# A change to a kernel

A Trainium2 kernel in Tile. Each change is traced through the code before it is run; then its result is given, and at the end why.

## The inputs

From the reference program:

~~~python
D_MODEL = 1024
BATCH = 1
SEQ = 512
DEPTH = 2
HEAD_DIM = 64
N_HEADS_A = D_MODEL // HEAD_DIM
WIDTH_A = N_HEADS_A * HEAD_DIM
N_Q_HEADS_B = D_MODEL // HEAD_DIM
N_KV_HEADS_B = 4
GROUP_B = N_Q_HEADS_B // N_KV_HEADS_B
WIDTH_B = N_Q_HEADS_B * HEAD_DIM
KV_WIDTH_B = N_KV_HEADS_B * HEAD_DIM
WINDOW = 128
Q_BLOCK = 128
ROT_DIM = HEAD_DIM // 4
ROPE_THETA = 500000.0
EPS = 1e-6
N_A_LAYERS = DEPTH // 2
N_B_LAYERS = DEPTH - N_A_LAYERS
DEPTH_2 = 1
D_MIX = D_MODEL
HG_HEADS = 4
HG_DK = 128
HG_DV = 128
HG_WIDTH = HG_HEADS * HG_DV
HG_CHUNK = 64
SA_HEADS = 4
SA_HEAD_DIM = 64
SA_WIDTH = SA_HEADS * SA_HEAD_DIM
IDX_HEADS = 8
IDX_DIM = 32
IDX_TOPK_MAX = 256
IDX_TOPK_DIV = 4
CV_WIDTH = D_MIX - HG_WIDTH - SA_WIDTH
CV_WIDTH_FILTER = 31
D_FF = 4 * D_MODEL
N_MOD = 6
NEG_BIG = -1e30
TINY = 1e-30
D_IN = sum(IN_SIZES)
_drawn_inputs = setup_inputs
def setup_inputs(seed=0):
    out = dict(first_inputs(seed))
    for name, value in second_inputs(seed + 1).items():
        if name != "x":
            out[name + "_2"] = value
    return out
def setup_inputs(seed=0):
    import zlib
    import numpy as np
    out = dict(_drawn_inputs(seed))
    spreads = {}
    factors = {'norm_a_g': 7.429,
     'b_forget': 4.405,
     'qnorm_a_g': 8.0,
     'knorm_a_g': 8.0,
     'kv_norm_g': 8.0,
     'knorm_b_g': 8.0,
     'norm_b_g': 8.0,
     'qnorm_b_g': 8.0,
     'sinks': 64.0,
     'norm_mix_w_2': 31.368,
     'hg_onorm_w_2': 64.0,
     'cv_b_2': 200.0,
     'cv_ln_w_2': 200.0,
     'cv_ln_b_2': 200.0,
     'ada_b_2': 7.212,
     'norm_mlp_w_2': 8.0,
     'cv_w_2': 12.502,
     'mlp_w1_2': 7.846,
     'mlp_w2_2': 7.245}
    for name, (base, spread) in spreads.items():
        noise = np.random.default_rng([zlib.crc32(name.encode()), seed]).standard_normal(out[name].shape)
        drawn = base * np.exp(spread * noise) if base else spread * noise
        out[name] = __import__('jax').numpy.asarray(drawn.astype(out[name].dtype))
    for name, factor in factors.items():
        out[name] = (out[name] * factor).astype(out[name].dtype)
    return out
~~~

## The kernel

This version passes the check below. Parts that the changes do not touch are left out, as marked.

~~~python
from contextlib import ExitStack
import numpy as np
import concourse.bass as bass
import concourse.tile as tile
from concourse import mybir
from concourse._compat import with_exitstack
F32 = mybir.dt.float32
F32R = mybir.dt.float32r
BF16 = mybir.dt.bfloat16
U8 = mybir.dt.uint8
I32 = mybir.dt.int32
AF = mybir.ActivationFunctionType
ALU = mybir.AluOpType
AX = mybir.AxisListType
PSUM = bass.MemoryType.PSUM
DRAM = bass.MemoryType.DRAM
EPS = 1e-6
BIG = 1e30
NEG_BIG = -1e30
TINY = 1e-30
MAGIC = 12582912.0
COLS = {}
# ... lines 23 to 27 left out
NCOLS = _n
ROWS = {}
# ... lines 30 to 34 left out
NROWS = _n
CONST = {}
_n = 0
for _name, _w in (("ident", 128), ("causal", 128), ("band", 256), ("lev", 896)):
    CONST[_name] = (_n, _w)
    _n += _w
NCONST = _n
def _two_pi_parts():
    rest, parts = 2 * np.pi, []
    for _ in range(4):
        e = np.floor(np.log2(rest))
        c = np.floor(rest / 2.0 ** (e - 11)) * 2.0 ** (e - 11)
        parts.append(float(c))
        rest -= c
    return parts
@with_exitstack
def decoder_kernel(ctx: ExitStack, tc: tile.TileContext, a: dict, out: bass.AP, upto="all"):
    nc = tc.nc
    te, ve, ac, gp, sy = nc.tensor, nc.vector, nc.scalar, nc.gpsimd, nc.sync
    const = ctx.enter_context(tc.tile_pool(name="const", bufs=1))
    s8 = ctx.enter_context(tc.tile_pool(name="s8", bufs=10))
    wpool = ctx.enter_context(tc.tile_pool(name="wpool", bufs=1))
    work = ctx.enter_context(tc.tile_pool(name="work", bufs=1))
    small = ctx.enter_context(tc.tile_pool(name="small", bufs=1))
    psum = ctx.enter_context(tc.tile_pool(name="psum", bufs=1, space=PSUM))
    dram = ctx.enter_context(tc.tile_pool(name="dram", bufs=1, space=DRAM))
    def S8(shape, dt, name):
        return s8.tile(shape, dt, name=name, tag="s8")
    def W2(name, shape=(128, 512), dt=F32, tag="w2"):
        return work.tile(list(shape), dt, name=name, tag=tag, bufs={"w2": 8, "pt": 3}[tag])
    def S4(shape, name, dt=F32):
        return work.tile(list(shape), dt, name=name, tag="s4", bufs=7)
    def U4(name):
        return S4([128, 1024], name)
    def after(i, dep):
        tc.add_manual_dep(i.ins, dep.ins.name, mybir.DependencyInfo(mybir.DependencyClass.NoSync,
                          mybir.DependencyReason.DATA), reason="not before it is needed")
    def R4(name):
        return work.tile([128, 1024], F32, name=name, tag="r4", bufs=3)
    def SM(w, name):
        return small.tile([128, w], F32, name=name, tag=f"sm{w}", bufs=12 if w <= 8 else 6)
    def PM(name, shape=(128, 512), tag="mm"):
        return psum.tile(list(shape), F32, name=name, tag=tag, bufs={"mm": 3, "ss": 2, "tt": 2, "oo": 1}[tag])
    def ts(eng, o, i, s1, op0, s2=None, op1=None, **kw):
        if op1 is None:
            eng.tensor_scalar(o, i, s1, None, op0=op0, **kw)
        else:
            eng.tensor_scalar(o, i, s1, s2, op0=op0, op1=op1, **kw)
    def tt(eng, o, x, y, op):
        eng.tensor_tensor(o, x, y, op=op)
    def stt(o, x, s, y, op0, op1, **kw):
        ve.scalar_tensor_tensor(o, x, s, y, op0=op0, op1=op1, **kw)
    cst = const.tile([128, 512], F32, name="cst")
    sy.dma_start(cst, a["const"][:, 0:512])
    cols = const.tile([128, NCOLS], F32, name="cols")
    sy.dma_start(cols, a["cols"])
    for _c in ("qga", "qgb"):
        _o = COLS[_c][0]
        ve.tensor_scalar(cols[:, _o:_o + 1], cols[:, _o:_o + 1], -0.125, None, op0=ALU.mult)
    ident = cst[:, 0:128]
    causal = cst[:, 128:256]
    band = cst[:, 256:512]
    def col(name, j=0, n=1):
        o = COLS[name][0]
        return cols[:, o + j:o + j + n]
    def row_dma(dst, name, j=0, n=None):
        o, w = ROWS[name]
        n = w if n is None else n
        src = a["rows"][0:1, o + j:o + j + n]
        sy.dma_start(dst, src.to_broadcast([128, n]))
    rsm = const.tile([128, 88], F32, name="rsm")
    row_dma(rsm[:, 0:16], "sink")
    row_dma(rsm[:, 16:80], "ropeg")
    row_dma(rsm[:, 80:88], "freq")
    pos_i = const.tile([128, 4], I32, name="pos_i")
    sy.dma_start(pos_i, a["pos"])
    identb = const.tile([128, 128], BF16, name="identb")
    ve.tensor_copy(identb, ident)
    causb = const.tile([128, 128], BF16, name="causb")
    ve.tensor_copy(causb, causal)
    mhalf = const.tile([128, 16], F32, name="mhalf")
    gp.memset(mhalf, -0.5)
    ones1 = const.tile([128, 1], F32, name="ones1")
    gp.memset(ones1, 1.0)
    reset = const.tile([128, 512], F32, name="reset")
    gp.memset(reset, 1.0)
    gp.memset(reset.rearrange("p (c t) -> p c t", t=64)[:, :, 0:1], 0.0)
    def rstd(ss, w, n, name):
        m = SM(w, name + "m")
        ts(ve, m, ss, 1.0 / n, ALU.mult, EPS, ALU.add)
        r = SM(w, name + "r")
        tt(gp, r, m, mhalf[:, 0:w], ALU.pow)
        return r
    ropes = {}
    def rope_tables():
        pf = SM(4, "pf")
        ve.tensor_copy(pf, pos_i)
        ang = SM(32, "ang")
        tt(ve, ang.rearrange("p (t j) -> p t j", j=8), pf[:, :, None].to_broadcast([128, 4, 8]),
           rsm[:, None, 80:88].to_broadcast([128, 4, 8]), ALU.mult)
        n = SM(32, "n")
        ts(ve, n, ang, 1.0 / (2 * np.pi), ALU.mult, MAGIC, ALU.add)
        ts(ve, n, n, MAGIC, ALU.subtract)
        nh = SM(32, "nh")
        ts(ve, nh, n, 1.0 / 2048, ALU.mult, MAGIC, ALU.add)
        ts(ve, nh, nh, MAGIC, ALU.subtract, 2048.0, ALU.mult)
        nl = SM(32, "nl")
        tt(ve, nl, n, nh, ALU.subtract)
        r = ang
        for c in _two_pi_parts():
            for part in (nh, nl):
                r2 = SM(32, "rr")
                stt(r2, part, -c, r, ALU.mult, ALU.add)
                r = r2
        lim = 3.1415925
        rs = SM(32, "rs")
        ts(ve, rs, r, lim, ALU.min, -lim, ALU.max)
        rc = SM(32, "rc")
        ts(ve, rc, r, float(np.pi / 2), ALU.add)
        m = SM(32, "mm_")
        ts(ve, m, rc, float(np.pi), ALU.is_gt)
        rc2 = SM(32, "rc2")
        stt(rc2, m, float(-2 * np.pi), rc, ALU.mult, ALU.add)
        rc3 = SM(32, "rc3")
        ts(ve, rc3, rc2, lim, ALU.min, -lim, ALU.max)
        sn = SM(32, "sn")
        ac.activation(sn, rs, AF.Sin)
        cs = SM(32, "cs")
        ac.activation(cs, rc3, AF.Sin)
        sn3 = sn.rearrange("p (t j) -> p t j", j=8)
        cs3 = cs.rearrange("p (t j) -> p t j", j=8)
        for w, nm in ((0, "q"), (1, "k")):
            g1 = rsm[:, None, 16 + 32 * w:24 + 32 * w].to_broadcast([128, 4, 8])
            g2 = rsm[:, None, 24 + 32 * w:32 + 32 * w].to_broadcast([128, 4, 8])
            tab = const.tile([128, 4, 2, 2, 8], F32, name="rope" + nm)
            tt(ve, tab[:, :, 0, 0], cs3, g1, ALU.mult)
            tt(ve, tab[:, :, 0, 1], sn3, g1, ALU.mult)
            tt(ve, tab[:, :, 1, 1], cs3, g2, ALU.mult)
            stt(tab[:, :, 1, 0], sn3, -1.0, g2, ALU.mult, ALU.mult)
            ropes[nm] = tab
    rope_tables()
    def load_group(src, c=512, g=None, lo=ve):
        res = []
        for half in range(2):
            for q in range(2):
                r = wpool.tile([128, 2, c], F32, name="raw", tag="raw", bufs=2)
                sy.dma_start(r, src[:, 4 * half + 2 * q:4 * half + 2 * q + 2, :])
                wh = wpool.tile([128, 2, c], F32R, name="wh", tag="wh", bufs=5)
                wl = wpool.tile([128, 2, c], F32R, name="wl", tag="wl", bufs=5)
                if g is None:
                    ac.activation(wh, r, AF.Copy)
                    tt(lo, wl, r, wh.bitcast(F32), ALU.subtract)
                else:
                    for k in range(2):
                        kk = 4 * half + 2 * q + k
                        ac.activation(wh[:, k], r[:, k], AF.Identity, scale=g[:, kk:kk + 1])
                        stt(wl[:, k], r[:, k], g[:, kk:kk + 1], wh[:, k].bitcast(F32), ALU.mult, ALU.subtract)
                res.append((wh, wl))
        return res
    def mm3(o, pairs):
        n = len(pairs)
        for i, ((lh, ll), (rh, rl)) in enumerate(pairs):
            te.matmul(o, lh, rh, start=i == 0, stop=False)
            te.matmul(o, lh, rl, start=False, stop=False)
            te.matmul(o, ll, rh, start=False, stop=i == n - 1)
    def gemm_t(xt, w, tb, o):
        xh, xl = xt
        mm3(o, [((xh[k // 4][:, k % 4, tb * 128:tb * 128 + 128], xl[k // 4][:, k % 4, tb * 128:tb * 128 + 128]),
                 (w[k // 2][0][:, k % 2], w[k // 2][1][:, k % 2])) for k in range(8)])
    def gemm_w(xt, w, c0, m, o):
        xh, xl = xt
        mm3(o, [((w[k // 2][0][:, k % 2, c0:c0 + m], w[k // 2][1][:, k % 2, c0:c0 + m]),
                 (xh[k // 4][:, k % 4], xl[k // 4][:, k % 4])) for k in range(8)])
    def new_xt(name):
        return ([S8([128, 4, 512], F32R, name + f"h{i}") for i in range(2)],
                [S8([128, 4, 512], F32R, name + f"l{i}") for i in range(2)])
    def split_ps(xh, xl, ps):
        ac.activation(xh, ps, AF.Copy)
        tt(ve, xl, ps, xh.bitcast(F32), ALU.subtract)
    def to_xt(xt, u, tb):
        for q in range(2):
            pt = PM("pt", (128, 4, 128), "tt")
            for k in range(4):
                te.transpose(pt[:, k], u[:, (4 * q + k) * 128:(4 * q + k + 1) * 128], ident)
            split_ps(xt[0][q][:, :, tb * 128:tb * 128 + 128], xt[1][q][:, :, tb * 128:tb * 128 + 128], pt)
    def norm_r(h, u, name):
        ss = SM(1, name + "s")
        ac.activation(u, h, AF.Square, accum_out=ss)
        return rstd(ss, 1, 1024, name)
    mod = const.tile([128, 48], F32, name="mod")
    ada = {"j": 0}
    def ada_step(n=1):
        if ada["j"] == 0:
            crow = U4("crow")
            row_dma(crow, "c")
            cact = R4("cact")
            ac.activation(cact, crow, AF.Tanh, scale=0.5)
            stt(cact, cact, 1.0, crow, ALU.add, ALU.mult)
            ts(ve, cact, cact, 0.5, ALU.mult)
            ada["c"] = cact
        for j in range(ada["j"], min(48, ada["j"] + n)):
            w = R4("adaw")
            sy.dma_start(w, a["ada"][j])
            ve.tensor_tensor_reduce(w, w, ada["c"], 1.0, 0.0, op0=ALU.mult, op1=ALU.add, accum_out=mod[:, j:j + 1])
            ada["j"] = j + 1
    hd = {}
    for nm in ("a", "b", "c"):
        hd[nm] = dram.tile([128, 4, 1024], F32, name="hd" + nm)
    cd = dram.tile([16, 512], F32, name="cd")
    nag = R4("nag")
    row_dma(nag, "nag")
    xta = new_xt("xa")
    for tb in range(4):
        xx = U4("xx")
        sy.dma_start(xx, a["x"][tb])
        u = U4("u")
        r = norm_r(xx, u, "na")
        stt(u, xx, r, nag, ALU.mult, ALU.mult)
        to_xt(xta, u, tb)
    wf = load_group(a["wf"], 16)
    pf_ = PM("pf_")
    gemm_w(xta, wf, 0, 16, pf_[0:16])
    z = W2("z")
    ac.activation(z[0:16], pf_[0:16], AF.Identity, bias=col("bf")[0:16])
    ab = W2("ab")
    ac.activation(ab[0:16], z[0:16], AF.Abs)
    uu = W2("uu")
    ac.activation(uu[0:16], ab[0:16], AF.Exp, scale=-1.0)
    dd = W2("dd")
    ts(ve, dd[0:16], uu[0:16], 2.0, ALU.add)
    ve.reciprocal(dd[0:16], dd[0:16])
    sA = W2("sA")
    tt(ve, sA[0:16], uu[0:16], dd[0:16], ALU.mult)
    sq_ = W2("sq_")
    tt(ve, sq_[0:16], sA[0:16], sA[0:16], ALU.mult)
    pq = W2("pq")
    ts(ve, pq[0:16], sq_[0:16], 1.0 / 17, ALU.mult)
    for c in (15, 13, 11, 9, 7, 5, 3):
        stt(pq[0:16], pq[0:16], 1.0 / c, sq_[0:16], ALU.add, ALU.mult)
    stt(pq[0:16], pq[0:16], 1.0, sA[0:16], ALU.add, ALU.mult)
    ts(ve, pq[0:16], pq[0:16], 2.0, ALU.mult)
    stt(z[0:16], z[0:16], 0.0, pq[0:16], ALU.min, ALU.subtract)
    cc = W2("cc")
    ve.tensor_tensor_scan(cc[0:16], ones1[0:16].to_broadcast([16, 512]), z[0:16], 0.0, op0=ALU.mult, op1=ALU.add)
    ac.dma_start(cd, cc[0:16])
    def headnorm(ps, nh, name):
        sq = W2("sq")
        ac.activation(sq[:, :nh * 64], ps, AF.Square)
        ss = SM(8, name + "s")
        ve.tensor_reduce(ss[:, :nh], sq[:, :nh * 64].rearrange("p (h d) -> p h d", d=64), axis=AX.X, op=ALU.add)
        m = SM(8, name + "m")
        ts(ve, m[:, :nh], ss[:, :nh], 1.0 / 64, ALU.mult, EPS, ALU.add)
        r = SM(8, name + "r")
        tt(gp, r[:, :nh], m[:, :nh], mhalf[:, :nh], ALU.pow)
        qn = W2("qn")
        tt(ve, qn[:, :nh * 64].rearrange("p (h d) -> p h d", d=64), ps.rearrange("p (h d) -> p h d", d=64),
           r[:, :nh, None].to_broadcast([128, nh, 64]), ALU.mult)
        return qn
    def qk_group(xt, w, gcol, dst):
        for tb in range(4):
            ps = PM("psq")
            gemm_t(xt, w, tb, ps)
            qn = headnorm(ps, 8, "hn")
            ada_step()
            pt = PM("pt", (128, 4, 128), "tt")
            for p in range(4):
                te.transpose(pt[:, p], qn[:, p * 128:(p + 1) * 128], ident)
            ac.activation(dst[:, :, tb * 128:(tb + 1) * 128], pt, AF.Identity, scale=gcol)
    def v_group(xt, w, dst, c=512):
        for tb in range(4):
            ps = PM("psv")
            gemm_t(xt, w, tb, ps[:, :c])
            ac.activation(dst[:, tb], ps[:, :c], AF.Copy)
            ada_step()
    def prob(S, pos_row, n, init, nm, l, name):
        Sp = W2("Sp")
        ve.tensor_tensor_reduce(Sp[:, :n], S, pos_row, 1.0, init, op0=ALU.add, op1=ALU.min, accum_out=nm)
        P = W2("P")
        ac.activation(P[:, :n], Sp[:, :n], AF.Exp, bias=nm, scale=-1.0, accum_out=l)
        return P
    def normalise(P, l):
        rl = SM(1, "rl")
        ve.reciprocal(rl, l)
        gp.tensor_scalar(P, P, rl, 1.0, op0=ALU.mult, op1=ALU.mult)
    cnt = [0]
    def evac(o, i):
        cnt[0] += 1
        if cnt[0] % 2:
            ac.activation(o, i, AF.Copy)
        else:
            ve.tensor_copy(o, i)
    def fox_pair(qT, kT, v, p, pos_of, O):
        for i in range(4):
            n = 128 * (i + 1)
            PT = []
            for s in range(2):
                S = PM("S", tag="ss")
                pos_row, tri = pos_of(s, i)
                te.matmul(S[:, :n], qT[64 * s:64 * s + 64, p, i * 128:i * 128 + 128],
                          kT[64 * s:64 * s + 64, p, 0:n], start=True, stop=not tri)
                if tri:
                    te.matmul(S[:, n - 128:n], identb, causb, start=False, stop=True)
                nm, l = SM(1, "nm"), SM(1, "l")
                P = prob(S[:, :n], pos_row, n, 3e38, nm, l, "fx")
                normalise(P[:, :n], l)
                pt = PM("ptp", (128, 4, 128), "tt")
                for j in range(i + 1):
                    te.transpose(pt[:, j], P[:, j * 128:(j + 1) * 128], ident)
                T = W2("PT", (128, 4, 128), tag="pt")
                evac(T[:, :i + 1], pt[:, :i + 1])
                PT.append(T)
            for j in range(i + 1):
                for s in range(2):
                    te.matmul(O[64 * s:64 * s + 64, i * 128:(i + 1) * 128],
                              v[:, j, (2 * p + s) * 64:(2 * p + s + 1) * 64], PT[s][:, j],
                              start=j == 0, stop=j == i)
    def gate_unit(xt, w, c0):
        ps = PM("psg")
        gemm_w(xt, w, c0, 128, ps)
        t = W2("tg")
        ac.activation(t, ps, AF.Tanh, scale=0.5)
        y = W2("yg")
        return y, ve.scalar_tensor_tensor(y, t, 1.0, ps, op0=ALU.add, op1=ALU.mult)
    def finish_og(xt, k, o_ap, y):
        og = W2("og")
        stt(og, o_ap, 0.5, y, ALU.mult, ALU.mult)
        xh, xl = xt[0][k // 4][:, k % 4], xt[1][k // 4][:, k % 4]
        gp.tensor_scalar(xh, og, 1.0, 0.0, op0=ALU.mult, op1=ALU.add)
        tt(ve, xl, og, xh.bitcast(F32), ALU.subtract)
    xto = ([None, None], [None, None])
    osb = {}
    def gates(xt, wsrc, half, og, o_of, g=None):
        wg = load_group(wsrc, g=g)
        og[0][half] = S8([128, 4, 512], F32R, "ogh")
        og[1][half] = S8([128, 4, 512], F32R, "ogl")
        for m in range(4):
            y, last = gate_unit(xt, wg, 128 * m)
            ada_step()
            finish_og(og, 4 * half + m, o_of(m), y)
        return last
    for half in range(2):
        wq = load_group(a["wa"][3 * half])
        qT = S8([128, 4, 512], F32, "qT")
        qk_group(xta, wq, col("qga"), qT)
        wk = load_group(a["wa"][3 * half + 1])
        kT = S8([128, 4, 512], F32, "kT")
        qk_group(xta, wk, col("kga"), kT)
        wv = load_group(a["wa"][3 * half + 2])
        v = S8([128, 4, 512], F32, "v")
        v_group(xta, wv, v)
        for p in range(4):
            ck = S4([128, 2, 512], "ck")
            for s in range(2):
                h = 8 * half + 2 * p + s
                ac.dma_start(ck[:, s], cd[h:h + 1, :].to_broadcast([128, 512]))
            O = PM("O", tag="oo")
            fox_pair(qT, kT, v, p, lambda s, i: (ck[:, s, :128 * (i + 1)], True), O)
            if p % 2 == 0:
                osb[half, p // 2] = S4([128, 2, 512], "osb")
            ac.activation(osb[half, p // 2][:, p % 2], O, AF.Copy)
    for half in range(2):
        lastg = gates(xta, a["wa"][6 + half], half, xto, lambda m: osb[half, m // 2][:, m % 2])
    def residual(xt, wname, src, dst, late, gcast=None, then=None):
        hs = [S8([128, 2, 1024], F32, "hres") for _ in range(2)]
        for i in range(2):
            for j in range(2):
                after(sy.dma_start(hs[i][:, j], src(2 * i + j)), late)
        for cg in range(2):
            w = load_group(a[wname][cg])
            for tb in range(4):
                ps = PM("pso")
                gemm_t(xt, w, tb, ps)
                hv = hs[tb // 2][:, tb % 2, cg * 512:(cg + 1) * 512]
                if gcast is None:
                    tt(ve, hv, ps, hv, ALU.add)
                else:
                    t = W2("gm")
                    tt(ve, t, ps, gcast[:, cg * 512:(cg + 1) * 512], ALU.mult)
                    tt(gp, hv, t, hv, ALU.add)
                if cg == 1:
                    if dst is not None:
                        ac.dma_start(dst[:, tb], hs[tb // 2][:, tb % 2])
                    then(tb, hs[tb // 2][:, tb % 2])
    xtb = new_xt("xb")
    def after_a(tb, h):
        if upto == "A":
            sy.dma_start(out[tb], h)
            return
        u = U4("ub")
        r = norm_r(h, u, "nb")
        ts(ve, u, h, r, ALU.mult)
        to_xt(xtb, u, tb)
    residual(xto, "woa", lambda tb: a["x"][tb], hd["a"], lastg, then=after_a)
    if upto == "A":
        return
    def rope(qn, nh, tab):
        q4 = qn[:, :nh * 64].rearrange("p (h d) -> p h d", d=64)
        U = W2("ropeu", (128, 8, 2, 8))
        V = W2("ropev", (128, 8, 2, 8))
        for x0, t, o in ((0, 0, U), (8, 1, V)):
            tt(gp, o[:, :nh], q4[:, :, None, x0:x0 + 8].to_broadcast([128, nh, 2, 8]),
               tab[:, None, t].to_broadcast([128, nh, 2, 8]), ALU.mult)
        tt(gp, q4[:, :, 0:16], U[:, :nh].rearrange("p h a b -> p h (a b)"),
           V[:, :nh].rearrange("p h a b -> p h (a b)"), ALU.add)
    kvT = S8([128, 2, 2, 512], F32, "kvT")
    kTb = kvT[:, 0]
    vb = kvT[:, 1].rearrange("p m (t c) -> p (m t) c", c=256)
    wkv = load_group(a["wkv"], g=col("kvg", 0, 8))
    for tb in range(4):
        ps = PM("pskv")
        gemm_t(xtb, wkv, tb, ps)
        kn = headnorm(ps[:, 0:256], 4, "hk")
        ac.activation(vb[:, tb], ps[:, 256:512], AF.Copy)
        rope(kn, 4, ropes["k"][:, tb])
        pt = PM("pt", (128, 4, 128), "tt")
        for m in range(2):
            te.transpose(pt[:, m], kn[:, m * 128:(m + 1) * 128], ident)
        ac.activation(kTb[:, :, tb * 128:(tb + 1) * 128], pt[:, :2], AF.Identity, scale=col("kgb"))
    nsink = const.tile([128, 16], F32, name="nsink")
    ts(ve, nsink, rsm[:, 0:16], -1.0, ALU.mult)
    nbg = col("nbg", 0, 8)
    xto = ([None, None], [None, None])
    OT = {}
    for m in range(2):
        wq = load_group(a["wb"][m], g=nbg)
        qT = S8([128, 4, 512], F32, "qTb")
        for tb in range(4):
            ps = PM("psq")
            gemm_t(xtb, wq, tb, ps)
            qn = headnorm(ps, 8, "hn")
            rope(qn, 8, ropes["q"][:, tb])
            pt = PM("pt", (128, 4, 128), "tt")
            for p in range(4):
                te.transpose(pt[:, p], qn[:, p * 128:(p + 1) * 128], ident)
            ac.activation(qT[:, :, tb * 128:(tb + 1) * 128], pt, AF.Identity, scale=col("qgb"))
        for i in range(2):
            OT[m, i] = S4([128, 2, 512], "OT")
        for n in range(4):
            k0, nk = (0, 128) if n == 0 else ((n - 1) * 128, 256)
            nm, l = SM(8, "nm8"), SM(8, "l8")
            Ps = [S4([128, 4, 256], "Pb") for _ in range(2)]
            for s in range(2):
                for i2 in range(2):
                    S = PM("S", (128, 2, 256), tag="ss")
                    for ii in range(2):
                        i = 2 * i2 + ii
                        te.matmul(S[:, ii, :nk], qT[64 * s:64 * s + 64, i, n * 128:n * 128 + 128],
                                  kTb[64 * s:64 * s + 64, m, k0:k0 + nk], start=True, stop=True)
                    for ii in range(2):
                        i = 2 * i2 + ii
                        j = s * 4 + i
                        Sp = W2("Spb")
                        ve.tensor_tensor_reduce(Sp[:, :nk], S[:, ii, :nk], band[:, 256 - nk:256], 1.0,
                                                nsink[:, m * 8 + j:m * 8 + j + 1], op0=ALU.add, op1=ALU.min,
                                                accum_out=nm[:, j:j + 1])
                        ac.activation(Ps[s][:, i, :nk], Sp[:, :nk], AF.Exp, bias=nm[:, j:j + 1], scale=-1.0,
                                      accum_out=l[:, j:j + 1])
            e = SM(8, "e8")
            tt(ve, e, nm, rsm[:, m * 8:m * 8 + 8], ALU.add)
            ac.activation(e, e, AF.Exp)
            rl = SM(8, "rl8")
            tt(ve, rl, l, e, ALU.add)
            ve.reciprocal(rl, rl)
            O = PM("Ob", (128, 4, 128), tag="oo")
            nkb = nk // 128
            PTs = {}
            for s in range(2):
# ... lines 502 to 504 left out
                for kb in range(nkb):
                    pt = PM("ptp", (128, 4, 128), "tt")
                    for i in range(4):
                        te.transpose(pt[:, i], Ps[s][:, i, kb * 128:kb * 128 + 128], ident)
                    T = W2("PT", (128, 4, 128), tag="pt")
                    evac(T, pt)
                    PTs[s, kb] = T
            for kb in range(nkb):
                for s in range(2):
                    g = 2 * m + s
                    te.matmul(O[64 * s:64 * s + 64], vb[:, n - nkb + 1 + kb, g * 64:g * 64 + 64],
                              PTs[s, kb], start=kb == 0, stop=kb == nkb - 1)
            for i in range(2):
                evac(OT[m, i][:, :, n * 128:(n + 1) * 128], O[:, 2 * i:2 * i + 2])
    for m in range(2):
        lastg = gates(xtb, a["wb"][2 + m], m, xto, lambda i: OT[m, i // 2][:, i % 2], g=nbg)
    ada_step(48)
    tt(ve, mod, mod, col("adab", 0, 48), ALU.add)
    def mod_row(part, name, w=None):
        r = R4(name)
        if w is not None:
            row_dma(r, w)
        for q in range(2):
# ... lines 528 to 540 left out
    def after_b(tb, h):
        if upto == "B":
            sy.dma_start(out[tb], h)
            return
        u = U4("uc")
        r = norm_r(h, u, "nc")
        stt(u, h, r, A1, ALU.mult, ALU.mult)
        tt(gp, u, u, sh1, ALU.add)
        to_xt(xtc, u, tb)
# ... lines 550 to 552 left out
    levm = const.tile([128, 7, 128], U8, name="levm")
# ... lines 554 to 559 left out
        ps = PM("psi")
# ... lines 561 to 564 left out
    for tb in range(4):
        ps = PM("psv2")
# ... lines 567 to 571 left out
    def score(tb):
# ... lines 573 to 575 left out
        for h in range(8):
            S = PM("Si", tag="ss")
# ... lines 578 to 607 left out
    for tb in (1, 2, 3):
# ... lines 609 to 612 left out
        ps = PM("psqk")
# ... lines 614 to 616 left out
    glu = S4([128, 2, 542], "glu")
# ... lines 618 to 620 left out
        ps = PM("psc")
# ... lines 622 to 635 left out
    lb = const.tile([128, 4], F32, name="lb")
    tt(ve, lb, lbt, lbt, ALU.subtract)
    oml = const.tile([128, 4], F32, name="oml")
    ts(ve, oml, lb, -1.0, ALU.mult, 1.0, ALU.add)
    onr = const.tile([128, 512], F32, name="onr")
# ... lines 641 to 643 left out
    def hg_project(hh):
# ... lines 645 to 648 left out
        for j in range(2):
# ... lines 650 to 652 left out
            E = W2("E")
# ... lines 654 to 676 left out
        for tb in range(4):
# ... lines 678 to 685 left out
    def hg_head(h, kG, qv, gv, gg):
# ... lines 687 to 703 left out
        AT = W2("AT", (128, 4, 128), tag="pt")
        OFF = S4([128, 6, 128], "OFF")
        ps = PM("psA", (128, 4, 128), "ss")
# ... lines 707 to 709 left out
        for lev in range(9):
# ... lines 711 to 713 left out
            X = W2("X")
            if lev < 6:
                ref = vw(G)[:, :, 0, b - 1:b].to_broadcast([128, npair, b])
                tt(ve, vw(X)[:, :, 1], vw(G)[:, :, 1], ref, ALU.subtract)
                tt(ve, vw(X)[:, :, 0], ref, vw(G)[:, :, 0], ALU.subtract)
            else:
                nb = b // 64
                v5 = lambda t: t.rearrange("p (n s c t) -> p n s c t", s=2, c=nb, t=64)
                ofv = of[:, (lev - 6) * 8:(lev - 6) * 8 + 8].rearrange("p (n s c) -> p n s c", s=2, c=nb)
                for n_ in range(npair):
                    tt(ve, v5(X)[:, n_, 1], v5(G)[:, n_, 1],
                       ofv[:, n_, 1, :, None].to_broadcast([128, nb, 64]), ALU.add)
                    tt(ve, v5(X)[:, n_, 0], ofv[:, n_, 0, :, None].to_broadcast([128, nb, 64]),
                       v5(G)[:, n_, 0], ALU.subtract)
            ac.activation(X, X, AF.Exp)
            tt(ve, vw(X)[:, :, 1], vw(q)[:, :, 1], vw(X)[:, :, 1], ALU.mult)
            tt(gp, vw(X)[:, :, 0], vw(k)[:, :, 0], vw(X)[:, :, 0], ALU.mult)
            ps = PM("psA", (128, 4, 128), "ss")
            if lev < 7:
                for c in range(4):
                    x = X[:, c * 128:(c + 1) * 128]
                    te.matmul(ps[:, c], x, x, start=True, stop=True)
                ve.copy_predicated(AT, levm[:, lev:lev + 1].to_broadcast([128, 4, 128]), ps)
            elif lev == 7:
                for c in range(2):
                    te.matmul(ps[:, c], X[:, 256 * c:256 * c + 128], X[:, 256 * c + 128:256 * c + 256],
                              start=True, stop=True)
                ac.activation(OFF[:, 0:2], ps[:, 0:2], AF.Copy)
            else:
                for c in range(2):
                    te.matmul(ps[:, 2 * c:2 * c + 2], X[:, 128 * c:128 * c + 128], X[:, 256:512],
                              start=True, stop=True)
                ac.activation(OFF[:, 2:6], ps, AF.Copy)
        off = {(0, 1): 0, (2, 3): 1, (0, 2): 2, (0, 3): 3, (1, 2): 4, (1, 3): 5}
        O = PM("Oh", (128, 4, 128), tag="oo")
        for i in range(4):
            for j in range(i + 1):
                te.matmul(O[:, i], AT[:, i] if i == j else OFF[:, off[j, i]], gv[:, j, jj * 128:(jj + 1) * 128],
                          start=j == 0, stop=j == i)
        sq = W2("sq")
# ... lines 754 to 757 left out
        on = W2("on", (128, 4, 128))
        tt(ve, on, O, r[:, :, None].to_broadcast([128, 4, 128]), ALU.mult)
        tt(gp, on, on, gg[:, :, jj * 128:(jj + 1) * 128], ALU.mult)
        pt = PM("pth", (128, 4, 128), "tt")
        for tb in range(4):
            te.transpose(pt[:, tb], on[:, tb], ident)
        evac(mixa[:, h], pt.rearrange("p a b -> p (a b)"))
    hg0 = hg_project(0)
    for p in range(2):
        O = PM("Od", tag="oo")
        fox_pair(sqk[:, 0:2], sqk[:, 2:4], svw, p,
                 lambda s, i: (causal, False) if i == 0 else (pos_m[i], False), O)
        evac(mixb[:, p], O)
    cv = S4([128, 2, 512], "cv")
    for m in range(2):
        w0 = COLS["cvw"][0] + 31 * m
        if m == 0:
            ts(ve, cv[:, m], glu[:, m, 0:512], cols[:, w0:w0 + 1], ALU.mult)
        else:
            ac.activation(cv[:, m], glu[:, m, 0:512], AF.Copy, scale=cols[:, w0:w0 + 1])
        for j in range(1, 31):
            g, wj = glu[:, m, j:j + 512], cols[:, w0 + j:w0 + j + 1]
            if m == 0:
                stt(cv[:, m], g, wj, cv[:, m], ALU.mult, ALU.add)
            else:
                t = W2("tap")
                ac.activation(t, g, AF.Copy, scale=wj)
                tt(gp, cv[:, m], cv[:, m], t, ALU.add)
        ac.activation(cv[:, m], cv[:, m], AF.Identity, bias=col("cvb", m), scale=0.5)
    ct = S4([128, 4, 256], "ct")
    for q in range(2):
        pt = PM("ptc", (128, 2, 2, 128), "tt")
        for t2 in range(2):
            for m in range(2):
                tb = 2 * q + t2
                te.transpose(pt[:, t2, m], cv[:, m, tb * 128:(tb + 1) * 128], ident)
        for t2 in range(2):
            tb = 2 * q + t2
            st = SM(6, "bst")
            x = pt[:, t2].rearrange("p a b -> p (a b)")
# ... lines 798 to 803 left out
            tt(gp, rr, vr, mhalf[:, 0:1], ALU.pow)
            ts(ve, ct[:, tb], x, mv[:, 0:1], ALU.subtract, rr, ALU.mult)
    for m in range(2):
        pt = PM("ptd", (128, 4, 128), "tt")
        for tb in range(4):
            te.transpose(pt[:, tb], ct[:, tb, m * 128:(m + 1) * 128], ident)
        zz = W2("zz")
        ac.activation(zz, pt.rearrange("p a b -> p (a b)"), AF.Identity, bias=col("lnb", m), scale=col("lnw", m))
        th = W2("th")
        ac.activation(th, zz, AF.Tanh, scale=0.5)
        ts(ve, zz, zz, 0.5, ALU.mult)
        stt(mixb[:, 2 + m], th, 1.0, zz, ALU.add, ALU.mult)
    hg1 = hg_project(1)
    for h in range(2):
# ... lines 818 to 821 left out
    for q, mx in ((1, mixb), (0, mixa)):
        for k in range(4):
            lastm = ac.activation(xtm[0][q][:, k], mx[:, k], AF.Copy)
            tt(ve, xtm[1][q][:, k], mx[:, k], xtm[0][q][:, k].bitcast(F32), ALU.subtract)
    g1 = mod_row(2, "g1")
    A2 = mod_row(4, "A2", "nmlp")
    sh2 = mod_row(3, "sh2")
    xtf = new_xt("xf")
    def after_c(tb, h):
        if upto == "C":
            sy.dma_start(out[tb], h)
            return
        u = U4("ud")
        r = norm_r(h, u, "nd")
        stt(u, h, r, A2, ALU.mult, ALU.mult)
        tt(gp, u, u, sh2, ALU.add)
        to_xt(xtf, u, tb)
# ... lines 839 to 887 left out
def _tform(w, c=512):
    w = w.reshape(8, 128, -1, c)
    return w.transpose(2, 1, 0, 3)
def _pc(v):
    return v.reshape(-1, 128).T
def _layout(i):
    f = np.float32
    A = {}
# ... lines 896 to 920 left out
    cols = np.zeros((128, NCOLS), f)
    def put(name, v, rows=slice(None)):
        c, n = COLS[name]
        cols[rows, c:c + n] = v
    two = lambda g: np.tile(g.reshape(64), 2)[:, None]
# ... lines 926 to 940 left out
    def rput(name, v):
        c, n = ROWS[name]
        rows[0, c:c + n] = v.reshape(-1)
# ... lines 944 to 966 left out
def kernel(**inputs):
    import concourse.bacc as bacc
    from concourse.bass_utils import run_bass_kernel_spmd
    arrays = _layout({n: np.asarray(v) for n, v in inputs.items()})
    nc = bacc.Bacc("TRN2", target_bir_lowering=False, num_devices=1)
    aps = {n: nc.dram_tensor(f"in_{n}", v.shape, mybir.dt.from_np(v.dtype), kind="ExternalInput").ap()
           for n, v in arrays.items()}
    out = nc.dram_tensor("out_0", (4, 128, 1024), F32, kind="ExternalOutput").ap()
    with tile.TileContext(nc) as tc:
        decoder_kernel(tc, aps, out)
    r = run_bass_kernel_spmd(nc, [{f"in_{n}": v for n, v in arrays.items()}], core_ids=[0])
    return r.results[0]["out_0"].reshape(1, 512, 1024)
~~~

## The check

Each version is built for the chip and then run in the instruction-level simulator with its race detector on. The run must end, and the outputs must be finite and agree with the reference within bounds. A version can fail by a data race, a semaphore race, a deadlock, NaN or inf, wrong values, a read of memory that it has not written, or a refusal by the build. The simulator fills memory that was never written with NaN and refuses most reads of bytes that still belong to an earlier tile. Tile gives a tile its slot at its first write; tiles of one tag take their slots in the order in which the code first writes them, while other ready work may be reordered; a deadlock over slots is found when the kernel is built. The race detector takes semaphore waits and drains, with what follows from them, as order. Queue order serves between TensorE's matmuls and transposes, except in the row-tile case below; on another engine it does not order a compute instruction's write after an earlier compute instruction's read, whatever the distance. It also counts as data races, when nothing orders them, two engines on one PSUM bank and 32-partition quadrant, reads included; two matmuls from different row tiles of one tiling mode into one bank and quadrant; and two Pool instructions in which different Q7 cores both read or both write the same 16 partitions, the cores being counted from each operand's start partition. A wait on an engine's compute instruction covers its earlier compute instructions. Most reads of SBUF or PSUM bytes last written under another tensor's name are refused, padding included.

## Change 1, to the kernel above

~~~diff
--- before.py
+++ after.py
@@ -84,10 +84,14 @@
         eng.tensor_tensor(o, x, y, op=op)
     def stt(o, x, s, y, op0, op1, **kw):
         ve.scalar_tensor_tensor(o, x, s, y, op0=op0, op1=op1, **kw)
+    xs = []
+    for tb in range(4):
+        xs.append(U4("xx"))
+        sy.dma_start(xs[tb], a["x"][tb])
     cst = const.tile([128, 512], F32, name="cst")
-    sy.dma_start(cst, a["const"][:, 0:512])
+    ac.dma_start(cst, a["const"][:, 0:512])
     cols = const.tile([128, NCOLS], F32, name="cols")
-    sy.dma_start(cols, a["cols"])
+    ac.dma_start(cols, a["cols"])
     for _c in ("qga", "qgb"):
         _o = COLS[_c][0]
         ve.tensor_scalar(cols[:, _o:_o + 1], cols[:, _o:_o + 1], -0.125, None, op0=ALU.mult)
@@ -101,13 +105,13 @@
         o, w = ROWS[name]
         n = w if n is None else n
         src = a["rows"][0:1, o + j:o + j + n]
-        sy.dma_start(dst, src.to_broadcast([128, n]))
+        ac.dma_start(dst, src.to_broadcast([128, n]))
     rsm = const.tile([128, 88], F32, name="rsm")
     row_dma(rsm[:, 0:16], "sink")
     row_dma(rsm[:, 16:80], "ropeg")
     row_dma(rsm[:, 80:88], "freq")
     pos_i = const.tile([128, 4], I32, name="pos_i")
-    sy.dma_start(pos_i, a["pos"])
+    ac.dma_start(pos_i, a["pos"])
     identb = const.tile([128, 128], BF16, name="identb")
     ve.tensor_copy(identb, ident)
     causb = const.tile([128, 128], BF16, name="causb")
@@ -172,7 +176,6 @@
             tt(ve, tab[:, :, 1, 1], cs3, g2, ALU.mult)
             stt(tab[:, :, 1, 0], sn3, -1.0, g2, ALU.mult, ALU.mult)
             ropes[nm] = tab
-    rope_tables()
     def load_group(src, c=512, g=None, lo=ve):
         res = []
         for half in range(2):
@@ -245,38 +248,15 @@
     row_dma(nag, "nag")
     xta = new_xt("xa")
     for tb in range(4):
-        xx = U4("xx")
-        sy.dma_start(xx, a["x"][tb])
+        xx = xs[tb]
         u = U4("u")
         r = norm_r(xx, u, "na")
         stt(u, xx, r, nag, ALU.mult, ALU.mult)
         to_xt(xta, u, tb)
-    wf = load_group(a["wf"], 16)
-    pf_ = PM("pf_")
-    gemm_w(xta, wf, 0, 16, pf_[0:16])
-    z = W2("z")
-    ac.activation(z[0:16], pf_[0:16], AF.Identity, bias=col("bf")[0:16])
-    ab = W2("ab")
-    ac.activation(ab[0:16], z[0:16], AF.Abs)
-    uu = W2("uu")
-    ac.activation(uu[0:16], ab[0:16], AF.Exp, scale=-1.0)
-    dd = W2("dd")
-    ts(ve, dd[0:16], uu[0:16], 2.0, ALU.add)
-    ve.reciprocal(dd[0:16], dd[0:16])
-    sA = W2("sA")
-    tt(ve, sA[0:16], uu[0:16], dd[0:16], ALU.mult)
-    sq_ = W2("sq_")
-    tt(ve, sq_[0:16], sA[0:16], sA[0:16], ALU.mult)
-    pq = W2("pq")
-    ts(ve, pq[0:16], sq_[0:16], 1.0 / 17, ALU.mult)
-    for c in (15, 13, 11, 9, 7, 5, 3):
-        stt(pq[0:16], pq[0:16], 1.0 / c, sq_[0:16], ALU.add, ALU.mult)
-    stt(pq[0:16], pq[0:16], 1.0, sA[0:16], ALU.add, ALU.mult)
-    ts(ve, pq[0:16], pq[0:16], 2.0, ALU.mult)
-    stt(z[0:16], z[0:16], 0.0, pq[0:16], ALU.min, ALU.subtract)
-    cc = W2("cc")
-    ve.tensor_tensor_scan(cc[0:16], ones1[0:16].to_broadcast([16, 512]), z[0:16], 0.0, op0=ALU.mult, op1=ALU.add)
-    ac.dma_start(cd, cc[0:16])
+    pending = []
+    def flush():
+        while pending:
+            pending.pop(0)()
     def headnorm(ps, nh, name):
         sq = W2("sq")
         ac.activation(sq[:, :nh * 64], ps, AF.Square)
@@ -286,26 +266,71 @@
         ts(ve, m[:, :nh], ss[:, :nh], 1.0 / 64, ALU.mult, EPS, ALU.add)
         r = SM(8, name + "r")
         tt(gp, r[:, :nh], m[:, :nh], mhalf[:, :nh], ALU.pow)
-        qn = W2("qn")
-        tt(ve, qn[:, :nh * 64].rearrange("p (h d) -> p h d", d=64), ps.rearrange("p (h d) -> p h d", d=64),
-           r[:, :nh, None].to_broadcast([128, nh, 64]), ALU.mult)
-        return qn
-    def qk_group(xt, w, gcol, dst):
+        def scaled():
+            qn = W2("qn")
+            tt(ve, qn[:, :nh * 64].rearrange("p (h d) -> p h d", d=64), ps.rearrange("p (h d) -> p h d", d=64),
+               r[:, :nh, None].to_broadcast([128, nh, 64]), ALU.mult)
+            return qn
+        return scaled
+    def rope(qn, nh, tab):
+        q4 = qn[:, :nh * 64].rearrange("p (h d) -> p h d", d=64)
+        U = W2("ropeu", (128, 8, 2, 8))
+        V = W2("ropev", (128, 8, 2, 8))
+        for x0, t, o in ((0, 0, U), (8, 1, V)):
+            tt(gp, o[:, :nh], q4[:, :, None, x0:x0 + 8].to_broadcast([128, nh, 2, 8]),
+               tab[:, None, t].to_broadcast([128, nh, 2, 8]), ALU.mult)
+        tt(gp, q4[:, :, 0:16], U[:, :nh].rearrange("p h a b -> p h (a b)"),
+           V[:, :nh].rearrange("p h a b -> p h (a b)"), ALU.add)
+    def forget():
+        wf = load_group(a["wf"], 16)
+        pf_ = PM("pf_")
+        gemm_w(xta, wf, 0, 16, pf_[0:16])
+        z = W2("z")
+        ac.activation(z[0:16], pf_[0:16], AF.Identity, bias=col("bf")[0:16])
+        ab = W2("ab")
+        ac.activation(ab[0:16], z[0:16], AF.Abs)
+        uu = W2("uu")
+        ac.activation(uu[0:16], ab[0:16], AF.Exp, scale=-1.0)
+        dd = W2("dd")
+        ts(ve, dd[0:16], uu[0:16], 2.0, ALU.add)
+        ve.reciprocal(dd[0:16], dd[0:16])
+        sA = W2("sA")
+        tt(ve, sA[0:16], uu[0:16], dd[0:16], ALU.mult)
+        sq_ = W2("sq_")
+        tt(ve, sq_[0:16], sA[0:16], sA[0:16], ALU.mult)
+        pq = W2("pq")
+        ts(ve, pq[0:16], sq_[0:16], 1.0 / 17, ALU.mult)
+        for c in (15, 13, 11, 9, 7, 5, 3):
+            stt(pq[0:16], pq[0:16], 1.0 / c, sq_[0:16], ALU.add, ALU.mult)
+        stt(pq[0:16], pq[0:16], 1.0, sA[0:16], ALU.add, ALU.mult)
+        ts(ve, pq[0:16], pq[0:16], 2.0, ALU.mult)
+        stt(z[0:16], z[0:16], 0.0, pq[0:16], ALU.min, ALU.subtract)
+        cc = W2("cc")
+        ve.tensor_tensor_scan(cc[0:16], ones1[0:16].to_broadcast([16, 512]), z[0:16], 0.0, op0=ALU.mult, op1=ALU.add)
+        ac.dma_start(cd, cc[0:16])
+    def qk_group(xt, w, gcol, dst, tab=None, n=8, off=None):
         for tb in range(4):
             ps = PM("psq")
             gemm_t(xt, w, tb, ps)
-            qn = headnorm(ps, 8, "hn")
-            ada_step()
-            pt = PM("pt", (128, 4, 128), "tt")
-            for p in range(4):
-                te.transpose(pt[:, p], qn[:, p * 128:(p + 1) * 128], ident)
-            ac.activation(dst[:, :, tb * 128:(tb + 1) * 128], pt, AF.Identity, scale=gcol)
+            flush()
+            scaled = headnorm(ps[:, :n * 64], n, "hn")
+            if off is not None:
+                ac.activation(off[:, tb], ps[:, n * 64:], AF.Copy)
+            def finish(tb=tb, scaled=scaled):
+                qn = scaled()
+                if tab is not None:
+                    rope(qn, n, tab[:, tb])
+                pt = PM("pt", (128, 4, 128), "tt")
+                for p in range(n // 2):
+                    te.transpose(pt[:, p], qn[:, p * 128:(p + 1) * 128], ident)
+                ac.activation(dst[:, :, tb * 128:(tb + 1) * 128], pt[:, :n // 2], AF.Identity, scale=gcol)
+            pending.append(finish)
     def v_group(xt, w, dst, c=512):
         for tb in range(4):
             ps = PM("psv")
             gemm_t(xt, w, tb, ps[:, :c])
+            flush()
             ac.activation(dst[:, tb], ps[:, :c], AF.Copy)
-            ada_step()
     def prob(S, pos_row, n, init, nm, l, name):
         Sp = W2("Sp")
         ve.tensor_tensor_reduce(Sp[:, :n], S, pos_row, 1.0, init, op0=ALU.add, op1=ALU.min, accum_out=nm)
@@ -377,6 +402,8 @@
         qT = S8([128, 4, 512], F32, "qT")
         qk_group(xta, wq, col("qga"), qT)
         wk = load_group(a["wa"][3 * half + 1])
+        if half == 0:
+            forget()
         kT = S8([128, 4, 512], F32, "kT")
         qk_group(xta, wk, col("kga"), kT)
         wv = load_group(a["wa"][3 * half + 2])
@@ -392,6 +419,9 @@
             if p % 2 == 0:
                 osb[half, p // 2] = S4([128, 2, 512], "osb")
             ac.activation(osb[half, p // 2][:, p % 2], O, AF.Copy)
+            ada_step(3)
+            if half == 1 and p == 0:
+                rope_tables()
     for half in range(2):
         lastg = gates(xta, a["wa"][6 + half], half, xto, lambda m: osb[half, m // 2][:, m % 2])
     def residual(xt, wname, src, dst, late, gcast=None, then=None):
@@ -427,29 +457,11 @@
     residual(xto, "woa", lambda tb: a["x"][tb], hd["a"], lastg, then=after_a)
     if upto == "A":
         return
-    def rope(qn, nh, tab):
-        q4 = qn[:, :nh * 64].rearrange("p (h d) -> p h d", d=64)
-        U = W2("ropeu", (128, 8, 2, 8))
-        V = W2("ropev", (128, 8, 2, 8))
-        for x0, t, o in ((0, 0, U), (8, 1, V)):
-            tt(gp, o[:, :nh], q4[:, :, None, x0:x0 + 8].to_broadcast([128, nh, 2, 8]),
-               tab[:, None, t].to_broadcast([128, nh, 2, 8]), ALU.mult)
-        tt(gp, q4[:, :, 0:16], U[:, :nh].rearrange("p h a b -> p h (a b)"),
-           V[:, :nh].rearrange("p h a b -> p h (a b)"), ALU.add)
     kvT = S8([128, 2, 2, 512], F32, "kvT")
     kTb = kvT[:, 0]
     vb = kvT[:, 1].rearrange("p m (t c) -> p (m t) c", c=256)
     wkv = load_group(a["wkv"], g=col("kvg", 0, 8))
-    for tb in range(4):
-        ps = PM("pskv")
-        gemm_t(xtb, wkv, tb, ps)
-        kn = headnorm(ps[:, 0:256], 4, "hk")
-        ac.activation(vb[:, tb], ps[:, 256:512], AF.Copy)
-        rope(kn, 4, ropes["k"][:, tb])
-        pt = PM("pt", (128, 4, 128), "tt")
-        for m in range(2):
-            te.transpose(pt[:, m], kn[:, m * 128:(m + 1) * 128], ident)
-        ac.activation(kTb[:, :, tb * 128:(tb + 1) * 128], pt[:, :2], AF.Identity, scale=col("kgb"))
+    qk_group(xtb, wkv, col("kgb"), kTb, ropes["k"], 4, vb)
     nsink = const.tile([128, 16], F32, name="nsink")
     ts(ve, nsink, rsm[:, 0:16], -1.0, ALU.mult)
     nbg = col("nbg", 0, 8)
@@ -458,15 +470,8 @@
     for m in range(2):
         wq = load_group(a["wb"][m], g=nbg)
         qT = S8([128, 4, 512], F32, "qTb")
-        for tb in range(4):
-            ps = PM("psq")
-            gemm_t(xtb, wq, tb, ps)
-            qn = headnorm(ps, 8, "hn")
-            rope(qn, 8, ropes["q"][:, tb])
-            pt = PM("pt", (128, 4, 128), "tt")
-            for p in range(4):
-                te.transpose(pt[:, p], qn[:, p * 128:(p + 1) * 128], ident)
-            ac.activation(qT[:, :, tb * 128:(tb + 1) * 128], pt, AF.Identity, scale=col("qgb"))
+        qk_group(xtb, wq, col("qgb"), qT, ropes["q"])
+        flush()
         for i in range(2):
             OT[m, i] = S4([128, 2, 512], "OT")
         for n in range(4):
@@ -771,18 +776,9 @@
     cv = S4([128, 2, 512], "cv")
     for m in range(2):
         w0 = COLS["cvw"][0] + 31 * m
-        if m == 0:
-            ts(ve, cv[:, m], glu[:, m, 0:512], cols[:, w0:w0 + 1], ALU.mult)
-        else:
-            ac.activation(cv[:, m], glu[:, m, 0:512], AF.Copy, scale=cols[:, w0:w0 + 1])
+        ts(ve, cv[:, m], glu[:, m, 0:512], cols[:, w0:w0 + 1], ALU.mult)
         for j in range(1, 31):
-            g, wj = glu[:, m, j:j + 512], cols[:, w0 + j:w0 + j + 1]
-            if m == 0:
-                stt(cv[:, m], g, wj, cv[:, m], ALU.mult, ALU.add)
-            else:
-                t = W2("tap")
-                ac.activation(t, g, AF.Copy, scale=wj)
-                tt(gp, cv[:, m], cv[:, m], t, ALU.add)
+            stt(cv[:, m], glu[:, m, j:j + 512], cols[:, w0 + j:w0 + j + 1], cv[:, m], ALU.mult, ALU.add)
         ac.activation(cv[:, m], cv[:, m], AF.Identity, bias=col("cvb", m), scale=0.5)
     ct = S4([128, 4, 256], "ct")
     for q in range(2):
~~~

### Trace

1. Hunks in order.
 - Preamble: four `xx` tiles (tag `s4`, bufs 7) are created and loaded first; `cst`, `cols`, `pos_i` and `row_dma` move from `sy` to `ac`.
 - `rope_tables()` leaves the preamble.
 - The norm loop uses `xs[tb]`; the inline forget-gate block leaves; `pending`/`flush` appear.
 - `headnorm` returns a closure `scaled`; `rope` moves up; the gate block becomes `forget()`; `qk_group` defers its tail as `finish` and gains `tab`, `n`, `off`; `v_group` flushes. Tags: `mm` (3 banks), `tt` (2), `w2` (8), `sm8` (12).
 - `forget()` is called for half 0, after `wk = load_group(...)` and before wk's `qk_group`. Tags `raw` (2), `wh` (5), `wl` (5).
 - `ada_step(3)` per p, and `rope_tables()` at half 1, p 0. Tags `r4` (3), `s4`, `sm32` (6).
 - Layer B's K and Q loops use `qk_group`; an explicit `flush()` follows Q.
 - The convolution taps of m = 1 move to the vector engine; W2 `tap` goes.

2. Early loads. Do four `xx` tiles fit beside the `u` tiles? `s4` has 7 slots: xx0..xx3 take 4 and u0..u2 take 3. u3 needs one freed slot; xx0's last reader is `stt(u, xx, r, nag, ...)` at tb = 0, which waits for nothing later. It closes. DMAs issued from ACT are plain HWDGE copies without a cast, which the Trainium skill allows from SP or ACT.

3. Deferred `finish`. In `qk_group(xta, wq, ...)`, tb 0 writes psq0 and queues finish0. tb 1 writes psq1, then finish0 reads psq0 through `scaled()`. tb 2 writes psq2 into the third bank, and finish1 follows. tb 3 writes psq3 into the bank freed by psq0. The default arguments `tb=tb, scaled=scaled` bind the right trip; `ps` and `r` inside `scaled` belong to one `headnorm` call each. At the end finish3 is still pending, so psq3's bank is still owed a read. wq's own matmuls have no dependence on finish3, so the wq tiles can be released.

4. Weights around `forget()`. The code order is now:
 `wk = load_group(a["wa"][3 * half + 1])`
 `if half == 0: forget()`
 `qk_group(xta, wk, col("kga"), kT)`
 and `forget` opens with `wf = load_group(a["wf"], 16)`. Each `load_group` creates four `wh` and four `wl` tiles with `tag="wh", bufs=5` and `tag="wl", bufs=5`. A width of 16 columns does not give wf a tag of its own: it still takes one slot per tile.
 Slots by hand: wq holds 4 of 5 and wk0 takes the fifth. As wq's matmuls end, wk1, wk2, wk3 and wf0 take the four freed slots. Now wk holds 4 and wf0 holds 1. wf1, wf2 and wf3 each need a slot.

5. Question: can some wk tile be released before wf1 is written? Every wk tile is read in `gemm_t(xt, w, tb, ps)` for each of tb = 0..3, because k runs 0..7 through `w[k // 2]`. So release of wk0 needs wk's tb = 3 matmuls. In code order they follow `gemm_w(xta, wf, 0, 16, pf_[0:16])`, which needs wf1 from k = 2. Taken in program order, this is already a cycle: wf1 waits for wk's matmuls and those stand behind wf's.

6. Question: could reordering save it, with wk's matmuls placed ahead of the rest of wf's? First writes of one tag keep code order. Tag `mm` is written in the order psq3 (wq), pf_, psq0, psq1, psq2, psq3 (wk).
 pf_'s first matmul is at k = 0 and needs only wf0, which has a slot. So pf_ can take its bank with six matmuls done (k = 0 and 1), then stall at k = 2.
 psq0 of wk can then take the third bank. The banks are: wq's psq3, pf_, wk's psq0. Next psq1 needs one of them back.

7. Each bank in turn.
 - wq's psq3 is read by finish3, run by the `flush()` after wk's tb 0 gemm. Its first line is `qn = W2("qn")` written by `tt(ve, qn..., ps..., r...)`. Tag `w2` keeps code order: `forget` writes z, ab, uu, dd, sA, sq_, pq, cc before this qn. z's first write is `ac.activation(z[0:16], pf_[0:16], ...)`, which needs the finished pf_, hence wf1..wf3. So qn cannot be first written, and psq3 is not freed.
 - pf_ is freed only after that same activation of z.
 - wk's psq0 is read by `headnorm`, whose `sq = W2("sq")` also comes after z in tag `w2`, and by its own later finish. It is not freed.
 So wk's tb 1 gemm has no bank, tb 3 is never reached, and no wk tile is released. The loop is closed: wf1 → release of a wk slot → psq1 → a free `mm` bank → z → full pf_ → wf1. The number of ready instructions on other engines does not matter.

8. Check on the count: is there any other way for wf1 to find a slot? The five `wh` slots are wk0..wk3 and wf0; wf0 itself is reused only after the k = 0 and 1 matmuls. Those can run, as in step 6, and pf_ uses wf0 in no later k (`w[k // 2]` with k = 2 gives index 1). So wf0 can be released after k = 1, and step 5's reading that wf1 waits on wk alone needs correcting.

9. Correction followed through. With wf0 released, its `wh` and `wl` slots pass to wf1; k = 2 and 3 run; wf1 is released to wf2; then wf3 takes it, and k = 6 and 7 finish pf_. This uses just the one rotating slot. The `raw` buffers rotate likewise, since each `r` is freed once `wh` and `wl` are written. The slot order wf0, wf1, wf2, wf3 is code order. So the cycles of steps 5 and 7 break here: wf1's slot comes from wf0, whose readers all precede wf1's in PE order. pf_ completes, z follows, and wk's gemms proceed. After wf3 is released, wv0 takes that slot.

10. `forget` through the rest: W2 tiles z, ab, uu, dd, sA, sq_, pq, cc number eight, and each one's readers lie inside the block or earlier, so W2 turns over. `mm` holds wq's psq3, pf_ and then wk's psq0, three banks; then finish3 frees the first and z the second. `cd` is written by `ac.dma_start(cd, cc[0:16])` before the ck loads of p = 0, and Tile tracks that tile's write and read. It closes.

11. Flush order. wk's finish3 runs in `v_group` tb 0 after `gemm_t`, before `fox_pair` reads kT. wkv's finish3 runs in the first trip of wq's group, and the added `flush()` empties Q's before the scores. vb is written directly by `ac.activation(off[:, tb], ps[:, n * 64:], AF.Copy)`, with n = 4 giving columns 256:512. `pt[:, :2]` matches kTb's two planes. `ps[:, :256]` feeds a norm over 4 heads.

12. `ada` count: 2·4·3 = 24, then 8 calls in layer A's gates make 32, 8 in layer B's make 40, and `ada_step(48)` finishes 48 before `tt(ve, mod, mod, ...)`. In `r4`, nag is released before crow's work, cact holds one slot, and adaw turns over two. In `s4` during layer A's attention: up to four osb and the ck's being rotated; crow, made at half 0, p 0 beside one osb, dies after `stt(cact, ...)`.

13. `rope_tables` writes `ropes` at half 1, p 0, and the first reader is layer B's K group. Its `sm32` chain has six slots: `ang`, `n`, `nh`, `nl`, then the rr's, where each rr dies after the next; nh and nl live through the chain. Live there are nh, nl and two r's, so six suffice. After it: rs, rc, m, rc2, rc3, sn, cs, where sn and cs live to the end and the others die in turn. It sits after `rsm` and `pos_i` were loaded.

14. Convolution m = 1 now does `ts` and 30 `stt` in place on the vector engine, with its own 31 per-partition columns, in the same form as m = 0; x and y in SBUF, dense, same partition start. Values agree up to rounding.

15. Weighing. The riskiest access is wf taking `wh`/`wl` slots while wk holds four of five; it is closed by `w[k // 2]`, which lets each wf tile be released before the next is needed. The deferred psq read is closed by three `mm` banks. No other fault stands in the printed lines; `_layout` and the omitted parts are untouched. The forecast is a pass, with the slot rotation of step 9 as the remaining risk.

Verdict before the run: it passes the check (chance of passing: 77 in 100).

### Result

The version passed the check.

## Why change 1 passed

A near version read memory that it had not written, or went out of bounds:

~~~text
RuntimeError: Attempt to read data for sbuf tensor qTb_3684 (id: 820) accessed memory that's potentially conflicting with
  - ogh_2774 (line 62, id: 675)
~~~

From that version to this one:

~~~diff
--- before.py
+++ after.py
@@ -472,6 +472,5 @@
         qT = S8([128, 4, 512], F32, "qTb")
         qk_group(xtb, wq, col("qgb"), qT, ropes["q"])
-        if m == 0:
-            pass
+        flush()
         for i in range(2):
             OT[m, i] = S4([128, 2, 512], "OT")
~~~

The easiest place to break is the tail that `pending.append(finish)` puts off. After `qk_group(xtb, wq, col("qgb"), qT, ropes["q"])` the tail of tb = 3 is still queued, and it alone writes `qT[:, :, 384:512]` through `dst[:, :, tb * 128:(tb + 1) * 128]`. The score matmuls for n = 3 read exactly those columns, `qT[64 * s:64 * s + 64, i, n * 128:n * 128 + 128]`. The line `flush()` emits the write before that loop.

The near version has `if m == 0: pass` there. For m = 0 the next `flush()` comes only in the `qk_group` of m = 1, after the scores; for m = 1 no printed line flushes again, so those columns of `qTb` are read unwritten. The slot came from tag `s8`, where `ogh` also lives, and the message names that pair: a read of `qTb` over bytes of `ogh`. The rule is the check's: most reads of bytes still belonging to an earlier tile are refused. That n = 3 is the reading trip is inferred; the message gives no columns.

In the other groups the next gemm's `flush()` does this work: wk's for q, `v_group`'s for k, and wq's first trip for wkv.

On a chip. No chip run of this version is shown, and a pass in the simulator leaves that open.

The trace in hindsight. The forecast was right. Step 11 decided it: "the added `flush()` empties Q's before the scores". The slot count of step 9 also holds: wf0 serves only k = 0 and 1, so one `wh` and one `wl` slot rotate through wf1 to wf3.

False: step 5, "this is already a cycle"; step 6, that pf_ must "stall at k = 2"; and step 7, "The loop is closed". wf0's slot comes back after k = 1; steps 8 and 9 correct this. Step 15 names the wf slots as the riskiest access; the near version broke at the missing flush instead. The pass settles the doubt over slots and the `r4`, `s4` and `sm32` turnover. Reads in the left-out parts were rightly set aside.

To carry over. When a loop's tail is deferred into a queue that the next gemm drains, check for each group that a drain stands between its last trip and the first reader of its result, above all where no further gemm comes in between.
